# A change to a kernel

A Trainium2 kernel in raw Bass. Each change is traced through the code before it is run; then its result is given, and at the end why.

## The inputs

From the reference program:

~~~python
D_MODEL = 2048
BATCH = 1
SEQ = 256
DEPTH = 1
DEC_BATCH = 8
DEC_SEQ = 16
PAST_LEN = 128
CHUNK = 64
HEAD_DIM = 128
A_HEADS = 8
A_LEFT_CHUNKS = 8
A_WINDOW = A_LEFT_CHUNKS * CHUNK
REL_CLIP = 128
B_HEADS = 8
FOX_QBLOCK = 128
A_WIDTH = A_HEADS * HEAD_DIM
B_WIDTH = B_HEADS * HEAD_DIM
PEER_HEADS = 8
PEER_NKEYS = 128
PEER_EXPERTS = PEER_NKEYS * PEER_NKEYS
PEER_TOPK = 16
PEER_QDIM = 256
PEER_HALF = PEER_QDIM // 2
PEER_TOK_BLOCK = 64
FORGET_BIAS_INIT = 3.0
EPS = 1e-6
IN_SPLITS = (A_WIDTH, A_WIDTH, A_WIDTH, B_WIDTH, B_WIDTH, B_WIDTH, B_HEADS, D_MODEL, D_MODEL)
IN_WIDTH = sum(IN_SPLITS)
ATT_SCALE = HEAD_DIM ** -0.5
kernel_name = "hybrid_stream_chunkband_fox_peer_step"
_drawn_inputs = setup_inputs
def setup_inputs(seed: int = 0) -> dict:
    key = jax.random.key(seed)
    ks = jax.random.split(key, 24)
    nrm = lambda k, shape, scale: jax.random.normal(k, shape, jnp.float32) * scale
    la = min(A_WINDOW, PAST_LEN)
    return {
        "x_prompt": nrm(ks[0], (BATCH, SEQ, D_MODEL), 1.0),
        "x_sample": nrm(ks[1], (DEC_BATCH, DEC_SEQ, D_MODEL), 1.0),
        "cache_a_k": nrm(ks[2], (DEPTH, DEC_BATCH, la, A_HEADS, HEAD_DIM), 1.0),
        "cache_a_v": nrm(ks[3], (DEPTH, DEC_BATCH, la, A_HEADS, HEAD_DIM), 1.0),
        "cache_b_k": nrm(ks[4], (DEPTH, DEC_BATCH, PAST_LEN, B_HEADS, HEAD_DIM), 1.0),
        "cache_b_v": nrm(ks[5], (DEPTH, DEC_BATCH, PAST_LEN, B_HEADS, HEAD_DIM), 1.0),
        "cache_b_lf": jax.nn.log_sigmoid(FORGET_BIAS_INIT + nrm(ks[6], (DEPTH, DEC_BATCH, PAST_LEN, B_HEADS), 1.0)),
        "ln1": 1.0 + nrm(ks[7], (DEPTH, D_MODEL), 0.02),
        "w_in": nrm(ks[8], (DEPTH, D_MODEL, IN_WIDTH), D_MODEL ** -0.5),
        "b_f": FORGET_BIAS_INIT + nrm(ks[9], (DEPTH, B_HEADS), 0.5),
        "qn_a": 1.0 + nrm(ks[10], (DEPTH, HEAD_DIM), 0.02),
        "kn_a": 1.0 + nrm(ks[11], (DEPTH, HEAD_DIM), 0.02),
        "qn_b": 1.0 + nrm(ks[12], (DEPTH, HEAD_DIM), 0.02),
        "kn_b": 1.0 + nrm(ks[13], (DEPTH, HEAD_DIM), 0.02),
        "rel_bias": nrm(ks[14], (DEPTH, A_HEADS, 2 * REL_CLIP + 1), 0.1),
        "w_br_a": nrm(ks[15], (DEPTH, A_WIDTH, D_MODEL), A_WIDTH ** -0.5),
        "w_br_b": nrm(ks[16], (DEPTH, B_WIDTH, D_MODEL), B_WIDTH ** -0.5),
        "w_out": nrm(ks[17], (DEPTH, D_MODEL, D_MODEL), D_MODEL ** -0.5),
        "ln2": 1.0 + nrm(ks[18], (DEPTH, D_MODEL), 0.02),
        "w_pq": nrm(ks[19], (DEPTH, D_MODEL, PEER_HEADS * PEER_QDIM), D_MODEL ** -0.5),
        "sub_keys": nrm(ks[20], (DEPTH, 2, PEER_NKEYS, PEER_HALF), PEER_HALF ** -0.5),
        "peer_u": nrm(ks[21], (DEPTH, PEER_EXPERTS, D_MODEL), D_MODEL ** -0.5),
        "peer_v": nrm(ks[22], (DEPTH, PEER_EXPERTS, D_MODEL), PEER_HEADS ** -0.5),
    }
def setup_inputs(seed=0):
    import zlib
    import numpy as np
    out = dict(_drawn_inputs(seed))
    spreads = {}
    factors = {'ln1': 2.809, 'qn_a': 6.964, 'qn_b': 5.464, 'kn_b': 2.753, 'rel_bias': 3.186, 'ln2': 4.038}
    for name, (base, spread) in spreads.items():
        noise = np.random.default_rng([zlib.crc32(name.encode()), seed]).standard_normal(out[name].shape)
        drawn = base * np.exp(spread * noise) if base else spread * noise
        out[name] = __import__('jax').numpy.asarray(drawn.astype(out[name].dtype))
    for name, factor in factors.items():
        out[name] = (out[name] * factor).astype(out[name].dtype)
    return out
~~~

## The kernel

This version passes the check below. Parts that the changes do not touch are left out, as marked.

~~~python
from contextlib import ExitStack
import concourse.bass as bass
from concourse import mybir
F32 = mybir.dt.float32
U32 = mybir.dt.uint32
U8 = mybir.dt.uint8
ALU = mybir.AluOpType
ACT = mybir.ActivationFunctionType
AX = mybir.AxisListType.X
P = 128
D = 2048
KT = D // P
TT = 3
T = TT * P
CW = 512
HC = CW // P
NCH = D // CW
KP = 4
NP = KT // KP
HEADS = 8
GROUPS = HEADS // HC
# ... lines 22 to 47 left out
HEAD_SLOTS = SLOTS // NCH
# ... lines 49 to 54 left out
CHUNKS = 6 * GROUPS + 5 * NCH
GATES, OUT, PQ = 6 * GROUPS, 6 * GROUPS + 3 * NCH, 6 * GROUPS + 4 * NCH
class Count:
    def __init__(self, sem, by=1):
        self.sem, self.value, self.by = sem, 0, by
# ... lines 60 to 74 left out
class Front:
    def __init__(self, sem, name, tiles, chunk0, streams):
        self.tiles, self.n, self.tokens, self.chunk0, self.streams = tiles, len(tiles), len(tiles) * P, chunk0, streams
        self.v_bank = 1 if streams else 0
        self.blocks = 2 if streams else 3
        self.segments = [(0, 2)] if streams else [(0, 1), (1, 2)]
        self.own = slice(tiles[0], tiles[-1] + 1)
        self.x_loaded = sem(f"x_loaded_{name}")
        self.xT_loaded = sem(f"xT_loaded_{name}")
        self.x_squared = sem(f"x_squared_{name}")
        self.rstd_ready = sem(f"rstd_ready_{name}")
        self.f_done = sem(f"f_done_{name}")
        self.z_each = sem(f"z_each_{name}")
        self.z_ready = sem(f"z_ready_{name}")
        self.z_steps = sem(f"z_steps_{name}")
        self.lf_ready = sem(f"lf_ready_{name}")
        self.xT_scaled = sem(f"xT_scaled_{name}")
        self.proj_read = sem(f"proj_read_{name}")
        self.head_normed = sem(f"head_normed_{name}")
        self.turned = sem(f"turned_{name}")
        self.placed = sem(f"placed_{name}")
        self.lfb_ready = sem(f"lfb_ready_{name}")
        self.st_done = sem(f"st_done_{name}")
        self.st_copied = sem(f"st_copied_{name}")
        self.s_done = sem(f"s_done_{name}")
        self.biased = sem(f"biased_{name}")
        self.max_ready = sem(f"max_ready_{name}")
        self.exp_done = sem(f"exp_done_{name}")
        self.p_ready = sem(f"p_ready_{name}")
        self.pt_done = sem(f"pt_done_{name}")
# ... lines 105 to 111 stand in the diff
        self.m_placed = sem(f"m_placed_{name}")
        self.x_again = sem(f"x_again_{name}")
        self.h_ready = sem(f"h_ready_{name}")
        self.h_squared = sem(f"h_squared_{name}")
        self.xn2_ready = sem(f"xn2_ready_{name}")
        self.n_turned = sem(f"n_turned_{name}")
        self.n_placed = sem(f"n_placed_{name}")
        self.pq_read = sem(f"pq_read_{name}")
        self.pq_turned = sem(f"pq_turned_{name}")
        self.pq_placed = sem(f"pq_placed_{name}")
        self.key_done = sem(f"key_done_{name}")
        self.key_read = sem(f"key_read_{name}")
        self.k_stored = sem(f"k_stored_{name}")
        self.v_stored = sem(f"v_stored_{name}")
    def after(self, c, s=NP - 1):
        return NP * (self.chunk0 + c) + s + 1 + NP
class Experts:
    def __init__(self, sem, name, first, turns, urow, vrow):
        self.name, self.first, self.turns, self.urow, self.vrow = name, first, turns, urow, vrow
        self.u_loaded = [sem(f"u_loaded{n}_{name}") for n in range(len(urow))]
        self.v_loaded = [sem(f"v_loaded{n}_{name}") for n in range(len(vrow))]
        self.u_free = sem(f"u_free_{name}")
        self.v_free = sem(f"v_free_{name}")
        self.gelu_done = sem(f"gelu_done_{name}")
        self.acts_ready = sem(f"acts_ready_{name}")
        self.idx_now = sem(f"idx_now_{name}")
class Prompt:
    def __init__(self, sem, urow, vrow, dense, ES):
# ... lines 140 to 162 left out
def build(nc, a):
    with ExitStack() as ctx:
        def sb(name, shape, dt=F32):
            return ctx.enter_context(nc.sbuf_tensor(name, shape, dt))
        def sem(name):
            return ctx.enter_context(nc.semaphore(name))
        bigs = sb("bigs", [P, 8 * D])
        bigr = sb("bigr", [P, 9 * D])
# ... lines 171 to 178 left out
        wring = bigr[:, 0:4 * D].rearrange("p (a b c) -> p a b c", a=NP, b=KP)
        xTr = bigr[:, 4 * D:6 * D].rearrange("p (k n) -> p k n", k=KT)
        work = bigr[:, 6 * D:9 * D]
        stage = sb("stage", [P, 2, CW])
# ... lines 183 to 188 left out
        ident = sb("ident", [P, P])
# ... lines 190 to 192 left out
        clfb = fold[:, 13 * P:17 * P].rearrange("p (j b n) -> p j b n", j=HC, b=STREAMS)
# ... lines 194 to 203 left out
        hss = sb("hss", [P, 2, HC])
        hrs = sb("hrs", [P, 2, HC])
        hnw = sb("hnw", [P, 2, HC])
# ... lines 207 to 220 left out
        ps = ctx.enter_context(nc.psum_tensor("ps", [P, 8, CW], F32))
# ... lines 222 to 231 left out
        w_loaded = [sem(f"w_loaded{s}") for s in range(NP)]
# ... lines 233 to 251 left out
        S = Front(sem, "s", (2,), 0, True)
        R = Front(sem, "r", (0, 1), CHUNKS, False)
        def lay(F, xT, att, y, h, mixed, xn2, prob):
            F.xT, F.h = xT, h
            F.yT = y.rearrange("p (s j n) -> p s j n", s=2, j=HEADS)
            w = HC * F.tokens
            F.qT, F.kT = (att[:, i * w:(i + 1) * w].rearrange("p (j n) -> p j n", j=HC) for i in range(2))
            F.v = att[:, 2 * w:3 * w].rearrange("p (t c) -> p t c", t=F.n)
            F.lfb = att[:, 3 * w:4 * w].rearrange("p (t j n) -> p t j n", t=F.n, j=HC)
            F.mT = mixed[:, 0:KT * F.tokens].rearrange("p (k n) -> p k n", k=KT)
            F.gate = mixed[:, KT * F.tokens:KT * F.tokens + 2 * F.n * CW].rearrange("p (s t c) -> p s t c", s=2, t=F.n)
            F.xn2 = xn2
            F.pkeys = y.rearrange("p (t b n) -> p t b n", t=F.n, b=2 * PH)
            F.pqT = normed[:, 0:F.n, :].rearrange("p t c -> p (t c)").rearrange("p (j n) -> p j n", j=HC)
            F.prob, F.probT = (prob[:, i * 6 * P:i * 6 * P + 2 * F.blocks * P].rearrange("p (w n) -> p w n", w=2)
                               for i in range(2))
        lay(S, xTs, hs[:, :], yTs[:, :], hs[:, :].rearrange("p (t d) -> p t d", t=1), work,
            xn2s[:, :].rearrange("p (t d) -> p t d", t=1), pwork)
        lay(R, xTr, hr[:, :], yTr[:, :], hr[:, :].rearrange("p (t d) -> p t d", t=2), work,
            work[:, 0:2 * D].rearrange("p (t d) -> p t d", t=2), pwork)
        ckT = work[:, 0:2 * D].rearrange("p (j b n) -> p j b n", j=HC, b=STREAMS)
        cv = yTr[:, :].rearrange("p (j b n) -> p j b n", j=HC, b=STREAMS)
# ... lines 274 to 276 left out
        S.junk, R.junk = rows[:, 0, :], work[:, 0:D]
# ... lines 278 to 282 left out
        ER = Prompt(sem, [spare[:, 0:D], work[:, 2 * D:3 * D]] + ES.urow + ES.vrow + [wflat[:, n, :] for n in range(NP)],
# ... lines 284 to 286 left out
        hot_j = stage[:, :, :].rearrange("p b (q n) -> p b q n", q=QUAD)
        hot_i = normed[:, :, :].rearrange("p b (q n) -> p b q n", q=QUAD)
        early_j = [at.bitcast(U8).rearrange("p (b q n) -> p b q n", q=QUAD, n=P)[:, b, :, :]
                   for at in (stage[:, :, :].rearrange("p b c -> p (b c)"), spare[:, 2 * DC:]) for b in range(EARLY // 2)]
# ... lines 291 to 302 left out
        def _(sp):
            def chunk(n, pieces):
                for s, (w, k0, col) in enumerate(pieces):
                    sp.wait_ge(piece_done, NP * n + s + 1)
                    if not isinstance(n, int):
                        sp.sem_inc(sp_turn, 1)
                    src = w[k0 * P:(k0 + KP) * P, bass.ds(col, CW)].rearrange("(k p) c -> p k c", p=P)
                    sp.dma_start(wring[:, s, :, :], src).then_inc(w_loaded[s], 16)
            def full(w, col):
                return [(w, KP * s, col) for s in range(NP)]
            sp.dma_start(ln1s[:, :], a["ln1"]).then_inc(S.xT_loaded, 16)
            sp.dma_start(xTs[:, :, :], a["xTs"].rearrange("p (k n) -> p k n", k=KT)).then_inc(S.xT_loaded, 16)
            for F in (S, R):
                c0 = F.chunk0
                for G in range(2 * GROUPS):
                    br, g = G // GROUPS, G % GROUPS
                    for c in range(3):
                        chunk(c0 + 3 * G + c, full(a["w_in"], (3 * br + c) * WIDTH + g * CW))
                        if F is S and G == 0 and c == 0:
                            sp.dma_start(S.h, a["x"][2 * P:T, :].rearrange("(t p) d -> p t d", p=P)
                                         ).then_inc(S.x_loaded, 16)
                with sp.Fori(0, NCH) as i:
                    n = i * 3 + (c0 + GATES)
                    chunk(n, full(a["w_in"], GCOL + i * CW))
                    chunk(n + 1, full(a["w_in"], GCOL + D + i * CW))
                    chunk(n + 2, [(a["w_br_a"], 0, i * CW), (a["w_br_a"], KP, i * CW),
                                  (a["w_br_b"], 0, i * CW), (a["w_br_b"], KP, i * CW)])
# ... lines 330 to 333 left out
                with sp.Fori(0, NCH) as i:
                    chunk(i + (c0 + OUT), full(a["w_out"], i * CW))
                with sp.Fori(0, NCH) as i:
                    chunk(i + (c0 + PQ), full(a["w_pq"], i * CW))
# ... lines 338 to 350 left out
            for t in range(2):
                sp.wait_ge(ER.y_summed, 2 * (t + 1))
                sp.wait_ge(ER.v_free, SLOTS * (t + 1))
                sp.dma_start(a["y"][t * P:(t + 1) * P, :], R.h[:, t, :]).then_inc(y_stored, 16)
            sp.wait_ge(y_stored, 16 * TT)
        @block.gpsimd
        def _(pool):
# ... lines 358 to 373 left out
            link(pool.memset(ident[:, :], 0.0))
            link(select(ident[:, :], ALU.not_equal, 0, [[-1, P]], 1, 1.0))
# ... lines 376 to 393 left out
            pool.wait_ge(piece_done, NP + 3)
# ... lines 395 to 397 left out
            def load_caches(G):
                half = HC * STREAMS * P
                lo = (G % GROUPS) * half
                k, w = (("ckT_a", "cv_a"), ("ckT_b", "cv_b"))[G // GROUPS]
                for sm, dst, src, used in ((cache_loaded[0], ckT, a[k], S.st_done), (cache_loaded[1], cv, a[w], S.y_done)):
                    if G:
                        pool.wait_ge(used, HC * G)
                    elif used is S.y_done:
                        pool.wait_ge(piece_done, 3 * NP)
                    pool.dma_start(dst, src[:, lo:lo + half].rearrange("p (j b n) -> p j b n", j=HC, b=STREAMS)
# ... lines 408 to 413 left out
            for G in range(2 * GROUPS):
                if G:
                    load_caches(G)
                if G == 1:
                    pool.dma_start(R.h, a["x"][0:2 * P, :].rearrange("(t p) d -> p t d", p=P)).then_inc(R.x_loaded, 16)
                if G == 3:
                    pool.dma_start(ln2b, a["ln2"].partition_broadcast(P)).then_inc(ln2_loaded, 16)
                if G == 2:
                    pool.dma_start(xTr[:, :, :], a["xTr"].rearrange("p (k n) -> p k n", k=KT)).then_inc(R.xT_loaded, 16)
                br, cols = "ab"[G // GROUPS], slice((G % GROUPS) * CW, (G % GROUPS + 1) * CW)
                pool.wait_ge(S.head_normed, 2 * G + 2)
                pool.dma_start(a[f"k_{br}"][2 * P:T, cols], normed[:, 0, :]).then_inc(S.k_stored, 16)
                pool.wait_ge(S.proj_read, 3 * G + 3)
                pool.dma_start(a[f"v_{br}"][2 * P:T, cols], S.v[:, 0, :]).then_inc(S.v_stored, 16)
            pool.wait_ge(S.h_ready, NCH)
# ... lines 429 to 436 left out
            def gather(E, table, row, loaded, free, count, col):
                pool.wait_ge(free, count)
                pool.sem_inc(pool_turn, 1)
                pool.indirect_dma_start(row, None, table[:, :], bass.IndirectOffsetOnAxis(ap=col, axis=0)
                                        ).then_inc(loaded, 16)
            def turn(E, tau, at, first=False):
                if not first:
                    pool.wait_ge(E.u_free, tau * TURN)
                    pool.sem_inc(pool_turn, 1)
                pool.tensor_copy(idxnow[:, at, :], eidx_s[:, bass.ds(tau * TURN, TURN)]).then_inc(E.idx_now, 1)
# ... lines 447 to 461 left out
            pool.wait_ge(picked, NCH)
# ... lines 463 to 467 left out
            for k in range(2 * SLOTS):
                t, s = divmod(k, SLOTS)
                if s % HEAD_SLOTS == 0:
                    pool.wait_ge(picked, NCH * (t + 1) + s // HEAD_SLOTS + 1)
# ... lines 472 to 476 left out
                elif t and u >= UBUF[0] and s < UBUF[1]:
                    pool.wait_ge(piece_done, R.after(PQ + NCH - 1, s - 2))
                elif k >= UBUF[0]:
                    pool.wait_ge(ER.u_free, last_dot(u, k) + 1)
                pool.indirect_dma_start(ER.urow[u], None, a["peer_u"][:, :],
                                        bass.IndirectOffsetOnAxis(ap=eidx[t][:, s:s + 1], axis=0)
                                        ).then_inc(ER.u_loaded[u], 16)
            halves = a["peer_v"].rearrange("n (h d) -> (n h) d", h=2)
            for k in range(2 * SLOTS):
# ... lines 486 to 490 left out
                pool.indirect_dma_start(ER.vrow[k % VBUF], None, halves,
                                        bass.IndirectOffsetOnAxis(ap=hidx[:, t, s:s + 1], axis=0)
                                        ).then_inc(ER.v_loaded[k % VBUF], 16)
            pool.wait_ge(S.k_stored, 16 * 2 * GROUPS)
            pool.wait_ge(R.k_stored, 16 * 2 * GROUPS * 2)
            pool.wait_ge(lf_stored, 16)
        @block.tensor
        def _(pe):
            mm = pe.matmul
            sk = dict(skip_group_check=True)
            pe.sem_inc(piece_done, NP)
            def part(F, n, s, src, k0, bank, kt=KT):
                pe.wait_ge(w_loaded[s], (n + 1) * 16)
                for k in range(KP):
                    for t in range(F.n):
                        last = mm(ps[:, bank + t, :], src[:, k0 + k, t * P:(t + 1) * P], wring[:, s, k, :],
                                  start=(k0 + k == 0), stop=(k0 + k == kt - 1))
                last.then_inc(piece_done, 1)
            def chunk(F, n, src, bank):
                for s in range(NP):
                    part(F, n, s, src, KP * s, bank)
            def turn_tiles(F, u0, ready, done, read, src):
                for t in range(F.n):
# ... lines 514 to 517 left out
                    for j in range(HC):
                        last = pe.transpose(ps[:, 6 + u % 2, j * P:(j + 1) * P], src(t)[:, j * P:(j + 1) * P],
                                            ident[:, :])
                    last.then_inc(done, 1)
            def group(F, G, fill):
                br, H0, n, c0 = G // GROUPS, HC * G, F.n, F.chunk0
                if G == 0:
                    chunk(F, c0 + 3 * G, F.xT, 0)
                    chunk(F, c0 + 3 * G + 1, F.xT, 2)
                if not F.streams:
                    pe.wait_ge(F.proj_read, 3 * n * G + n)
                part(F, c0 + 3 * G + 2, 0, F.xT, 0, F.v_bank)
                part(F, c0 + 3 * G + 2, 1, F.xT, KP, F.v_bank)
# ... lines 531 to 538 left out
                part(F, c0 + 3 * G + 2, 2, F.xT, 2 * KP, F.v_bank)
                part(F, c0 + 3 * G + 2, 3, F.xT, 3 * KP, F.v_bank)
# ... lines 541 to 550 left out
                def cached_scores(j):
                    if H0 + j:
                        pe.wait_ge(F.st_copied, H0 + j)
                    out = ps[:, 3, 0:P]
# ... lines 555 to 560 left out
                def scores(j):
# ... lines 562 to 564 left out
                    A = ps[:, 4 + j % 2, :]
# ... lines 566 to 578 left out
                    if F.streams:
                        pe.wait_ge(F.st_copied, H + 1)
                        last = mm(A[:, 0:P], cst[:, j % 2, :], ident[:, :], start=False, stop=True, **sk)
                    elif last is None:
                        last = mm(A[:, 3 * P:3 * P + 1], ident[:, :], ident[:, 0:1], start=False, stop=True, **sk)
                    last.then_inc(F.s_done, 1)
                def turn_probs(j):
# ... lines 586 to 589 left out
                    for m in range(F.blocks):
                        last = pe.transpose(ps[:, 6, m * P:(m + 1) * P], F.prob[:, j % 2, m * P:(m + 1) * P],
                                            ident[:, :])
                    last.then_inc(F.pt_done, 1)
                def values(j):
# ... lines 595 to 598 left out
                    Y = ps[:, 7, :]
# ... lines 600 to 623 left out
                for j in range(HC):
                    turn_probs(j)
                    if j + 2 < HC:
                        if F.streams:
                            cached_scores(j + 2)
                    fill()
                    values(j)
                    if j + 2 < HC:
                        scores(j + 2)
                        fill()
            def forget_gate(F):
                pe.wait_ge(small_loaded, 16 * 8)
                pe.wait_ge(F.biased, HC)
                for t in range(F.n):
                    col = (F.tiles[0] + t) * HEADS
                    for k in range(KT):
                        last = mm(ps[:, 5, col:col + HEADS], F.xT[:, k, t * P:(t + 1) * P], wf[:, k, :],
                                  start=(k == 0), stop=(k == KT - 1))
                last.then_inc(F.f_done, 1)
            def front(F):
                n, c0 = F.n, F.chunk0
                pe.wait_ge(F.xT_scaled, 1)
                for G in range(2 * GROUPS):
                    pieces = iter([(c, s) for c in range(2) for s in range(NP)])
                    def fill():
                        c, s = next(pieces)
                        part(F, c0 + 3 * (G + 1) + c, s, F.xT, KP * s, 2 * c)
                    group(F, G, fill)
# ... lines 652 to 664 stand in the diff
                    part(F, i * 3 + (g0 + 2), 1, F.yT[:, 0, :, :], KP, 0, HEADS)
# ... lines 666 to 682 stand in the diff
                        pe.wait_ge(F.h_ready, u + 1)
                        if u >= 2:
                            pe.wait_ge(F.n_placed, u - 1)
                        for j in range(HC):
                            last = pe.transpose(ps[:, 6 + u % 2, j * P:(j + 1) * P], stage[:, t, j * P:(j + 1) * P],
                                                ident[:, :])
                        last.then_inc(F.n_turned, 1)
# ... lines 690 to 696 stand in the diff
                def keys(i):
                    for t in range(n):
                        u = n * i + t
                        pe.wait_ge(F.pq_placed, u + 1)
                        if u >= 2:
                            pe.wait_ge(F.key_read, u - 1)
                        for j in range(HC):
                            last = mm(ps[:, 4 + u % 2, j * P:(j + 1) * P], F.pqT[:, j, t * P:(t + 1) * P],
                                      subT[:, j % 2, :], start=(j == 0), stop=True, **sk)
                        last.then_inc(F.key_done, 1)
                def turn_pq(i):
                    turn_tiles(F, n * i, F.pq_read, F.pq_turned, F.pq_placed, lambda t: stage[:, t, :])
                for i in range(NCH):
                    if i >= 2:
                        pe.wait_ge(F.pq_read, n * (i - 1))
                    for s in range(NP):
                        if i and s == 1:
                            turn_pq(i - 1)
                        if i and s == 3:
                            keys(i - 1)
                        if i == 0:
                            if s == NP // 2:
                                turn_h(NCH - 1)
                            pe.wait_ge(F.n_placed, n * (s + 1))
                        part(F, c0 + PQ + i, s, F.xT, KP * s, 2 * (i % 2))
                turn_pq(NCH - 1)
                keys(NCH - 1)
            def turn_pair(t):
                pe.wait_ge(picked, NCH * (t + 2))
                for n in range(2):
                    last = pe.transpose(ps[:, 6, (2 * t + n) * P:(2 * t + n + 1) * P], pair[:, t, n, :], ident[:, :])
                last.then_inc(ER.pair_turned, 1)
            def turn_acts(t):
                pe.wait_ge(ER.acts_ready, t + 1)
                pe.transpose(ps[:, 7, t * P:(t + 1) * P], gates[t], ident[:, :]).then_inc(ER.act_turned, 1)
            def scatter(t):
                for q in range(QUADS):
# ... lines 734 to 739 left out
                    for n in range(QUAD):
                        last = mm(ps[:, 4 + b, n * P:(n + 1) * P], hot_a[t][:, b, n, :], hot_i[:, b, n, :],
                                  start=(n == 0), stop=True, **sk)
                    last.then_inc(ER.g_done, 1)
            def dense():
                pe.wait_ge(ER.g_placed, 2 * QUADS)
                for i in range(P):
                    b = i % VD
                    pe.wait_ge(ER.d_loaded[b], 16 * (i // VD + 1))
                    for t in range(2):
                        for c in range(2):
                            last = mm(ps[:, 2 * t + c, :], table[t][:, i, :], ER.dense[b][:, c * CW:(c + 1) * CW],
                                      start=(i == 0), stop=(i == P - 1))
                    last.then_inc(ER.d_done, 1)
            front(S)
            front(R)
# ... lines 756 to 761 left out
        def _(act):
# ... lines 763 to 772 left out
            act.sem_inc(S.m_placed, S.n)
            act.sem_inc(R.m_placed, R.n)
            def prepare(F):
                act.wait_ge(F.x_loaded, 16)
                for t in range(F.n):
                    act.activation(S.junk, F.h[:, t, :], ACT.Square,
# ... lines 779 to 790 left out
            def front(F, experts):
                n, t0 = F.n, F.tiles[0]
                def blocks(bank):
                    return ps[:, bank, :].rearrange("p (j n) -> p j n", j=HC)
                def place(u0, dst, turned, placed):
                    for t in range(n):
                        act.wait_ge(turned, u0 + t + 1)
                        act.activation(dst[:, :, t * P:(t + 1) * P], blocks(6 + (u0 + t) % 2), ACT.Copy
# ... lines 799 to 801 left out
                for G in range(2 * GROUPS):
                    H0, br, cols = HC * G, "ab"[G // GROUPS], slice((G % GROUPS) * CW, (G % GROUPS + 1) * CW)
                    for c in range(2):
                        act.wait_ge(piece_done, F.after(3 * G + c))
                        for t in range(n):
# ... lines 807 to 809 left out
                            act.activation(stage[:, t, :], ps[:, 2 * c + t, :], ACT.Copy, scale=scale(t)
# ... lines 811 to 821 left out
                    for t in range(n):
                        act.activation(F.v[:, t, :], ps[:, F.v_bank + t, :], ACT.Copy, scale=scale(t)).then_inc(F.proj_read, 1)
                    place(2 * n * G + n, F.kT, F.turned, F.placed)
                    if not F.streams:
                        act.wait_ge(F.head_normed, 2 * n * (G + 1))
                        act.wait_ge(F.proj_read, 3 * n * (G + 1))
                        for t in range(n):
                            rows_ = slice((t0 + t) * P, (t0 + t + 1) * P)
                            if G == 2 and t == 0:
                                act.wait_ge(S.lf_ready, 1)
                                act.wait_ge(R.lf_ready, 1)
# ... lines 833 to 836 left out
                    def copy_cached(j):
                        if F.streams:
                            act.wait_ge(F.st_done, H0 + j + 1)
                            act.activation(cst[:, j % 2, :], ps[:, 3, 0:P], ACT.Copy).then_inc(F.st_copied, 1)
                    def exps(j):
                        act.wait_ge(F.max_ready, H0 + j + 1)
                        for w, (m, k) in enumerate(F.segments):
                            x = F.prob[:, j % 2, m * P:(m + k) * P]
                            last = act.activation(x, x, ACT.Exp, bias=nmax[:, j % 2, w:w + 1],
                                                  accum_out=rowsum[:, j % 2, w:w + 1])
                        last.then_inc(F.exp_done, 1)
                    def copy_probs(j):
                        act.wait_ge(F.pt_done, H0 + j + 1)
                        act.activation(F.probT[:, j % 2, :], ps[:, 6, 0:F.blocks * P], ACT.Copy
                                       ).then_inc(F.pt_copied, 1)
                    def copy_y(j):
                        H = H0 + j
                        act.wait_ge(F.y_done, H + 1)
                        act.activation(F.yT[:, H // HEADS, H % HEADS, :], ps[:, 7, 0:F.tokens], ACT.Copy
                                       ).then_inc(F.y_copied, 1)
                    if G == 1:
                        log_sigmoid(F)
                    experts(HALVES[G][1])
                    copy_cached(0)
                    copy_cached(1)
                    exps(0)
                    exps(1)
                    for j in range(HC):
                        copy_probs(j)
                        if j + 2 < HC:
                            copy_cached(j + 2)
                        copy_y(j)
                        if j + 2 < HC:
                            experts(HALVES[G][2 + j])
# ... lines 871 to 890 stand in the diff
                        act.wait_ge(F.n_turned, u + 1)
                        act.activation(F.xT[:, i * HC:(i + 1) * HC, t * P:(t + 1) * P], blocks(6 + u % 2), ACT.Copy
                                       ).then_inc(F.n_placed, 1)
                for i in range(NCH):
                    if i:
                        place_h(i - 1)
                    if i < NCH - 1:
                        experts(OUT_HALVES[i])
                act.wait_ge(F.h_ready, n * NCH)
                for t in range(n):
                    act.activation(F.junk, F.h[:, t, :], ACT.Square, accum_out=ssq[:, 1, t0 + t:t0 + t + 1]
                                   ).then_inc(F.h_squared, 1)
                    act.wait_ge(F.h_squared, t + 1)
                root(rstd[:, 1, t0:t0 + n])
                place_h(NCH - 1)
                def place_query(i):
                    for t in range(n):
                        u = n * i + t
                        act.wait_ge(F.pq_turned, u + 1)
                        if i:
                            act.wait_ge(F.key_done, n * i)
                        act.activation(F.pqT[:, :, t * P:(t + 1) * P], blocks(6 + u % 2), ACT.Copy
                                       ).then_inc(F.pq_placed, 1)
                def read_keys(i):
                    for t in range(n):
                        u = n * i + t
                        act.wait_ge(F.key_done, u + 1)
                        act.activation(F.pkeys[:, t, i * HC:(i + 1) * HC, :], blocks(4 + u % 2), ACT.Copy
                                       ).then_inc(F.key_read, 1)
                act.wait_ge(F.k_stored, 16 * 2 * GROUPS * n)
                for i in range(NCH):
                    act.wait_ge(piece_done, F.after(PQ + i))
                    for t in range(n):
# ... lines 924 to 926 left out
                        act.activation(stage[:, t, :], ps[:, 2 * (i % 2) + t, :], ACT.Copy,
                                       scale=rstd[:, 1, t0 + t:t0 + t + 1]).then_inc(F.pq_read, 1)
                    if i == 0:
                        experts(OUT_HALVES[NCH - 1])
# ... lines 931 to 937 left out
            prepare(S)
            front(S, lambda *_: None)
# ... lines 940 to 946 left out
            front(R, stream_turns)
            gate_exps(1)
            def place_pair(t):
                act.wait_ge(ER.pair_turned, t + 1)
                act.activation(pairT[t], ps[:, 6, 2 * t * P:(2 * t + 2) * P].rearrange("p (n t) -> p n t", n=2),
                               ACT.Copy).then_inc(ER.pair_placed, 1)
# ... lines 953 to 969 left out
            def scaled(t, q):
# ... lines 971 to 975 left out
                for n in range(QUAD):
                    last = act.activation(hot_a[t][:, g % 2, n, :], hot[:, n, :], ACT.Copy,
# ... lines 978 to 990 left out
            def prompt_gelu(t):
# ... lines 992 to 994 left out
                act.activation(ractT[:, t, :], ps[:, 7, t * P:(t + 1) * P], ACT.Copy).then_inc(ER.act_placed, 1)
                act.wait_ge(ER.act_placed, t + 1)
            def place_table(t, q):
                g = QUADS * t + q
                act.wait_ge(ER.g_done, g + 1)
                act.activation(table[t][:, :, q * QUAD:(q + 1) * QUAD],
                               ps[:, 4 + g % 2, :].rearrange("p (t i) -> p i t", t=QUAD), ACT.Copy
# ... lines 1002 to 1018 left out
            act.wait_ge(ER.pair_placed, 2)
            early_distances(0)
            for q in range(EARLY):
                if q + 1 < EARLY:
                    early_distances(q + 1)
                early_hot(q)
            prompt_gelu(1)
            scaled(1, 0)
            for q in range(QUADS):
                if q + 1 < QUADS:
                    scaled(1, q + 1)
                place_table(1, q)
        @block.vector
        def _(dve):
            order, roots = Count(dve_order), Count(root_done)
            def step(ins):
                order.inc(ins)
            def settle():
                dve.wait_ge(dve_order, order.value)
            def link(ins):
                step(ins)
                settle()
            def root(dst, src, work_, width):
                link(dve.tensor_scalar(src, src, 1.0 / width, EPS, ALU.mult, ALU.add))
                dve.reciprocal(dst, src).then_inc(ss_ready, 1)
                roots.value += 1
                dve.wait_ge(root_done, roots.value)
                link(dve.tensor_tensor(work_, dst, dst, ALU.mult))
# ... lines 1047 to 1054 stand in the diff
                    last = dve.tensor_scalar(F.xT[:, k, :], F.xT[:, k, :], ln1s[:, k:k + 1], None, ALU.mult)
                last.then_inc(F.xT_scaled, 1)
                if F is S:
                    dve.wait_ge(small_loaded, 16 * 8)
                    for c in (0, 2):
                        link(dve.tensor_scalar(gains[:, c, :], gains[:, c, :], ATT_SCALE, None, ALU.mult))
                dve.wait_ge(F.x_squared, F.n)
                root(rstd[:, 0, F.own], ssq[:, 0, F.own], nwork[:, F.own], D)
                dve.sem_inc(F.rstd_ready, 1)
            def forget_gate(F):
                dve.wait_ge(F.f_done, 1)
                for t in F.tiles:
                    dve.scalar_tensor_tensor(lfw[:, 0, t, :], ps[:, 5, t * HEADS:(t + 1) * HEADS],
                                             rstd[:, 0, t:t + 1], bfs[:, :], ALU.mult, ALU.add).then_inc(F.z_each, 1)
                dve.wait_ge(F.z_each, F.n)
                dve.sem_inc(F.z_ready, 1)
                dve.wait_ge(F.z_steps, 3)
                dve.scalar_tensor_tensor(lf[:, F.own, :], lfw[:, 0, F.own, :], 0.0, lfw[:, 1, F.own, :], ALU.min,
                                         ALU.subtract).then_inc(F.lf_ready, 1)
            def front(F, experts, between=None):
                n, t0 = F.n, F.tiles[0]
                for G in range(2 * GROUPS):
                    br, g, H0 = G // GROUPS, G % GROUPS, HC * G
                    for c in range(2):
                        for t in range(n):
                            dve.wait_ge(F.proj_read, 3 * n * G + n * c + t + 1)
                            if c:
                                dve.wait_ge(F.turned, 2 * n * G + t + 1)
# ... lines 1083 to 1085 left out
                            elif F is R:
                                dve.wait_ge(S.key_done, NCH)
                            link(dve.tensor_tensor(normed[:, t, :], stage[:, t, :], stage[:, t, :], ALU.mult))
                            link(dve.tensor_reduce(hss[:, t, :], normed[:, t, :].rearrange("p (j n) -> p j n", j=HC),
                                                   AX, ALU.add))
                        root(hrs[:, 0:n, :], hss[:, 0:n, :], hnw[:, 0:n, :], P)
                        for t in range(n):
                            for j in range(HC):
                                blk = slice(j * P, (j + 1) * P)
                                last = dve.scalar_tensor_tensor(normed[:, t, blk], stage[:, t, blk],
# ... lines 1096 to 1098 left out
                        if c and br:
                            dve.wait_ge(F.lf_ready, 1)
                            for j in range(HC):
                                h = HC * g + j
# ... lines 1103 to 1112 left out
                    def bias(j):
                        H, h = H0 + j, HC * g + j
# ... lines 1115 to 1117 left out
                        A, X = ps[:, 4 + j % 2, :], F.prob[:, j % 2, :]
# ... lines 1119 to 1149 left out
                        last.then_inc(F.p_ready, 1)
                    if G == 1:
                        forget_gate(F)
                    bias(0)
                    bias(1)
                    norm(0)
                    norm(1)
                    experts(HALVES[G][2])
                    bias(2)
                    norm(2)
                    experts(HALVES[G][3])
                    bias(3)
                    norm(3)
                    experts(HALVES[G][4])
                    if F is S and G == 2:
                        prepare(R)
                for i in range(NCH):
                    experts(PASS_HALVES[i][0])
                    for s in range(2):
                        dve.wait_ge(piece_done, i * (3 * NP) + F.after(GATES + 2, 2 * s + 1))
                        for t in range(n):
                            dve.tensor_tensor(F.gate[:, s, t, :], ps[:, 2 * s + t, :], F.gate[:, s, t, :], ALU.mult
                                              ).then_inc(F.prod_ready, 1)
                        if s == 0:
                            experts(PASS_HALVES[i][1])
                    for t in range(n):
                        dve.wait_ge(F.prod_ready, i * (2 * n) + 2 * n)
# ... lines 1177 to 1183 stand in the diff
                    dve.wait_ge(piece_done, F.after(OUT + i))
                    for t in range(n):
                        ht = F.h[:, t, i * CW:(i + 1) * CW]
                        step(dve.tensor_tensor(ht, ps[:, 2 * (i % 2) + t, :], ht, ALU.add))
                    settle()
                    dve.wait_ge(ln2_loaded, 16)
                    for t in range(n):
                        if i:
                            dve.wait_ge(F.n_turned, n * (i - 1) + t + 1)
                        cols = slice(i * CW, (i + 1) * CW)
                        dve.tensor_tensor(stage[:, t, :], F.h[:, t, cols], ln2b[:, cols], ALU.mult).then_inc(F.h_ready, 1)
                    if i < NCH - 1:
                        experts(OUT_HALVES[i])
                dve.wait_ge(F.h_squared, n)
                root(rstd[:, 1, t0:t0 + n], ssq[:, 1, t0:t0 + n], nwork[:, t0:t0 + n], D)
                dve.sem_inc(F.rstd_ready, 1)
                experts(OUT_HALVES[NCH - 1])
                for t in range(n):
                    dve.scalar_tensor_tensor(F.xn2[:, t, :], F.h[:, t, :], rstd[:, 1, t0 + t:t0 + t + 1], ln2b,
                                             ALU.mult, ALU.mult).then_inc(F.xn2_ready, 1)
                for i in range(NCH):
                    experts(QUERY_HALVES[i], between if i else None)
            def top8(value, index, work_, half):
                both = list(zip(value, index, work_))
                lo = 8 * half
                for v_, _, w in both:
                    step(dve.max(v_[:, lo:lo + 8], w))
                settle()
# ... lines 1212 to 1218 left out
            def pick(F, k, scratch, parts):
# ... lines 1220 to 1224 left out
                def keys(half, lo, hi):
                    def run():
                        r = range(lo, hi)
                        if half == 0:
                            dve.wait_ge(F.key_read, F.n * (lo // HC) + t - F.tiles[0] + 1)
# ... lines 1230 to 1285 left out
                def name(i):
                    def run():
# ... lines 1288 to 1296 left out
                        dve.wait_ge(picked, NCH * k + i + 1)
# ... lines 1298 to 1309 left out
            def expert_acts(E, tau):
                dve.wait_ge(E.gelu_done, tau)
                dve.wait_ge(E.v_free, tau * TURN + (len(E.vrow) - TURN))
                dve.tensor_tensor(acts[:, :], gelu[:, :], gates_s[:, bass.ds(tau * TURN - TURN, TURN)],
# ... lines 1314 to 1338 left out
            prepare(S)
            front(S, lambda *_: None)
            dve.wait_ge(made, CONSTS)
            streams_place = Place()
            def stream_turns(halves, between=None):
                for tau, half in streams_place.next(halves):
                    expert_turn(ES, tau, S.xn2[:, 0, :], S.h[:, 0, :], first=streams_place.first(tau),
                                slots=range(half * TURN // 2, (half + 1) * TURN // 2), between=between)
            NU, NV = len(ES.urow), len(ES.vrow)
            dve.sem_inc(ES.u_free, NU)
            dve.sem_inc(ES.v_free, NV // 2)
            stages = pick(S, 0, work[:, D:D + DC], NCH)
            for i in range(NCH):
# ... lines 1352 to 1355 left out
            dve.sem_inc(ES.v_free, NV - NV // 2)
            stages = pick(R, 1, spare[:, D:D + DC], NCH)
# ... lines 1358 to 1360 left out
            front(R, stream_turns, pick_steps)
            assert TURNS == streams_place.turns
            last_rows(ES, TURNS, S.h[:, 0, :], pick_steps)
            finish_first = stages.pop()
            def dot(k):
# ... lines 1366 to 1368 left out
                dve.scalar_tensor_tensor(ER.urow[u], ER.urow[u], 1.0, R.xn2[:, t, :], ALU.mult, ALU.mult,
# ... lines 1370 to 1384 left out
            def add_half(k):
                t, s = divmod(k, SLOTS)
                v = k % VBUF
                h = R.h[:, t, DC:D]
# ... lines 1389 to 1393 left out
            stages += pick(R, 2, spare[:, D:D + DC], NCH)
# ... lines 1395 to 1418 left out
            for t in range(2):
                for c in range(2):
                    ht = R.h[:, t, c * CW:(c + 1) * CW]
                    dve.tensor_tensor(ht, ps[:, 2 * t + c, :], ht, ALU.add).then_inc(ER.y_summed, 1)
def kernel(x_prompt, x_sample, cache_a_k, cache_a_v, cache_b_k, cache_b_v, cache_b_lf, ln1, w_in, b_f,
# ... lines 1424 to 1471 left out
    S = TT * P - P
    def prompt(z, *rest):
        return z[:S].reshape(1, 1, S, *rest)
    def sample(z, *rest):
        return z[S:].reshape(1, STREAMS, SQ, *rest)
    hd = (HEADS, P)
    return (got["y"][:S].reshape(1, S, D), got["y"][S:].reshape(STREAMS, SQ, D),
# ... lines 1479 to 1481 left out
~~~

## The check

Each version is built for the chip and then run in the instruction-level simulator with its race detector on. The run must end, and the outputs must be finite and agree with the reference within bounds. A version can fail by a data race, a semaphore race, a deadlock, NaN or inf, wrong values, a read of memory that it has not written, or a refusal by the build. The simulator fills memory that was never written with NaN and refuses most reads of bytes that still belong to an earlier tile. The race detector takes semaphore waits and drains, with what follows from them, as order. Queue order serves between TensorE's matmuls and transposes, except in the row-tile case below; on another engine it does not order a compute instruction's write after an earlier compute instruction's read, whatever the distance. It also counts as data races, when nothing orders them, two engines on one PSUM bank and 32-partition quadrant, reads included; two matmuls from different row tiles of one tiling mode into one bank and quadrant; and two Pool instructions in which different Q7 cores both read or both write the same 16 partitions, the cores being counted from each operand's start partition. A wait on an engine's compute instruction covers its earlier compute instructions. Most reads of SBUF or PSUM bytes last written under another tensor's name are refused, padding included.

## Change 1, to the kernel above

~~~diff
--- before.py
+++ after.py
@@ -105,7 +105,6 @@
         self.pt_copied = sem(f"pt_copied_{name}")
         self.y_done = sem(f"y_done_{name}")
         self.y_copied = sem(f"y_copied_{name}")
-        self.mix_read = sem(f"mix_read_{name}")
         self.prod_ready = sem(f"prod_ready_{name}")
         self.mixed = sem(f"mixed_{name}")
         self.m_turned = sem(f"m_turned_{name}")
@@ -652,13 +651,22 @@
                     assert next(pieces, None) is None
                 pe.wait_ge(F.y_copied, 2 * HEADS)
                 pe.wait_ge(F.pt_copied, 2 * HEADS)
+                def turn_m(i):
+                    for t in range(n):
+                        pe.wait_ge(F.mixed, i * n + (t + 1))
+                        pe.wait_ge(F.m_placed, i * n + (t + 1))
+                        for j in range(HC):
+                            last = pe.transpose(ps[:, 6 + t % 2, j * P:(j + 1) * P], stage[:, t, j * P:(j + 1) * P],
+                                                ident[:, :])
+                        last.then_inc(F.m_turned, 1)
                 def gates_and_branches(i, filled=False):
                     g0 = c0 + GATES
                     read = 3 * n * 2 * GROUPS
                     if not filled:
-                        pe.wait_ge(F.mix_read, i * (2 * n) + n)
+                        pe.wait_ge(F.prod_ready, i * (2 * n) - n)
                         chunk(F, i * 3 + g0, F.xT, 0)
-                        pe.wait_ge(F.mix_read, i * (2 * n) + 2 * n)
+                        turn_m(i - 1)
+                        pe.wait_ge(F.prod_ready, i * (2 * n))
                         chunk(F, i * 3 + (g0 + 1), F.xT, 2)
                     pe.wait_ge(F.proj_read, i * (2 * n) + (read + n))
                     part(F, i * 3 + (g0 + 2), 0, F.yT[:, 0, :, :], 0, 0, HEADS)
@@ -666,17 +674,9 @@
                     pe.wait_ge(F.proj_read, i * (2 * n) + (read + 2 * n))
                     part(F, i * 3 + (g0 + 2), 2, F.yT[:, 1, :, :], 0, 2, HEADS)
                     part(F, i * 3 + (g0 + 2), 3, F.yT[:, 1, :, :], KP, 2, HEADS)
-                    for t in range(n):
-                        pe.wait_ge(F.mixed, i * n + t + 1)
-                        pe.wait_ge(F.m_placed, i * n + t + 1)
-                        for j in range(HC):
-                            last = pe.transpose(ps[:, 6 + t % 2, j * P:(j + 1) * P], stage[:, t, j * P:(j + 1) * P],
-                                                ident[:, :])
-                        last.then_inc(F.m_turned, 1)
                 gates_and_branches(0, True)
                 with pe.Fori(1, NCH) as i:
                     gates_and_branches(i)
-                pe.wait_ge(F.m_placed, n * NCH + n)
                 def turn_h(i):
                     for t in range(n):
                         u = n * i + t
@@ -690,7 +690,14 @@
                 for i in range(NCH):
                     if i >= 2:
                         pe.wait_ge(F.h_ready, n * (i - 1))
-                    chunk(F, c0 + OUT + i, F.mT, 2 * (i % 2))
+                    else:
+                        pe.wait_ge(F.prod_ready, 2 * n * NCH - (1 - i) * n)
+                    for s in range(NP):
+                        if i == 0 and s == NP - 2:
+                            turn_m(NCH - 1)
+                        if i == 0:
+                            pe.wait_ge(F.m_placed, n * (s + 2))
+                        part(F, c0 + OUT + i, s, F.mT, KP * s, 2 * (i % 2))
                     if i:
                         turn_h(i - 1)
                 pe.wait_ge(F.h_ready, n * (NCH - 1))
@@ -871,20 +878,25 @@
                             exps(j + 2)
                     if F is S and G == 2:
                         prepare(R)
+                def place_m(i):
+                    for t in range(n):
+                        act.wait_ge(F.m_turned, i * n + t + 1)
+                        act.activation(F.mT[:, i * HC:(i + 1) * HC, t * P:(t + 1) * P], blocks(6 + t % 2), ACT.Copy
+                                       ).then_inc(F.m_placed, 1)
                 for i in range(NCH):
                     for s in range(2):
                         act.wait_ge(piece_done, i * (3 * NP) + F.after(GATES + s))
-                        act.wait_ge(F.mix_read, i * (2 * n) + n * (s + 1))
+                        if i and s == 0:
+                            act.wait_ge(F.mixed, i * n)
                         for t in range(n):
                             act.activation(F.gate[:, s, t, :], ps[:, 2 * s + t, :], ACT.Sigmoid, scale=scale(t)
                                            ).then_inc(F.proj_read, 1)
+                        if i and s == 0:
+                            place_m(i - 1)
                         experts((PASS_HALVES[i][0] + s) // 2)
                     experts(PASS_HALVES[i][1])
-                    for t in range(n):
-                        act.wait_ge(F.m_turned, i * n + t + 1)
-                        act.activation(F.mT[:, bass.ds(i * HC, HC), t * P:(t + 1) * P], blocks(6 + t % 2), ACT.Copy
-                                       ).then_inc(F.m_placed, 1)
                     experts(PASS_HALVES[i][2])
+                place_m(NCH - 1)
                 def place_h(i):
                     for t in range(n):
                         u = n * i + t
@@ -1047,8 +1059,6 @@
                 link(dve.tensor_tensor(work_, work_, src, ALU.mult))
                 link(dve.tensor_scalar(work_, work_, -0.5, 1.5, ALU.mult, ALU.add))
                 link(dve.tensor_tensor(dst, dst, work_, ALU.mult))
-            dve.sem_inc(S.mix_read, 2 * S.n)
-            dve.sem_inc(R.mix_read, 2 * R.n)
             def prepare(F):
                 dve.wait_ge(F.xT_loaded, 32 if F is S else 16)
                 for k in range(KT):
@@ -1177,7 +1187,6 @@
                         dve.wait_ge(F.m_placed, i * n + t + 1)
                         dve.tensor_tensor(stage[:, t, :], F.gate[:, 0, t, :], F.gate[:, 1, t, :], ALU.add
                                           ).then_inc(F.mixed, 1)
-                    dve.sem_inc(F.mix_read, 2 * n)
                     experts(PASS_HALVES[i][2])
                 dve.wait_ge(F.x_again, 16)
                 for i in range(NCH):
~~~

### Trace

1. The diff, in order.
 - `Front`: semaphore `mix_read` removed.
 - PE: new `turn_m(i)` (banks 6 and 7, `stage`, `mixed`, `m_placed`, `m_turned`). In `gates_and_branches`, the `mix_read` waits become `prod_ready` waits, and `turn_m(i - 1)` sits between the two gate chunks.
 - PE: the transposes at the end of each pass are removed, and so is the wait `m_placed >= n*NCH + n`.
 - PE output projection: `prod_ready` waits for i = 0 and 1. Chunk 0 is split into parts with `m_placed` waits, and `turn_m(3)` precedes part 2.
 - ACT: `place_m`, run one pass late. The `mix_read` waits become one wait on `mixed`, and `place_m(3)` follows the loop.
 - DVE: all `mix_read` increments are removed.

2. Is each removed `mix_read` wait on PE replaced by a wait of the right size? DVE raises `prod_ready` n times for s=0 and n times for s=1 in each pass. Gate chunk 0 of pass i writes bank 0 (and 1 for R). Its last reader is the s=0 product of pass i-1, which completes at (i-1)\*2n + n = 2ni - n, the new wait. Gate chunk 1 writes bank 2 (and 3), whose readers finish at 2ni, again the new wait. With R (n=2) at i=1 these are 2 and 4; at i=3 they are 10 and 12. The ACT reads of the same banks came earlier, since the branch parts wait on `proj_read`. Pass 0 goes through `filled=True` and needs neither. This closes.

3. Can ACT overwrite `F.gate` while DVE still reads it? The adds of pass i-1 read both halves and raise `mixed`, which reaches i\*n after them. ACT executes `act.wait_ge(F.mixed, i * n)` at s=0, before both sigmoid groups of pass i. The s=1 write follows on the same engine, after that wait. For i=0 no add has run. The DVE product into `F.gate` follows `piece_done` of branch parts that PE issued after `proj_read`, so the sigmoid is finished. Closed.

4. Is `stage` safe with the transposes delayed? DVE's add of pass i, tile t, waits `m_placed >= i*n + t + 1`. ACT seeds `m_placed` with n, so this value means tile t of `place_m(i-1)` is complete. That follows `m_turned`, which follows the PE read of `stage[:, t]`. For R, pass 1, the counts are 3 and 4: seed 2 plus the two placements of pass 0. In pass 3 they are 7 and 8. After the loop, DVE writes `stage` for `h_ready` following `piece_done` of OUT chunk 0. Its part 3 was issued after `m_placed >= 5n`, so `turn_m(3)` has been read and placed. Closed.

5. Banks 6 and 7. `turn_m(i)` waits `m_placed >= i*n + t + 1`, so the ACT copy from bank 6+t of pass i-1 is done before the overwrite. Attention's uses end with the `y_copied` and `pt_copied` waits before pass 0. R uses bank 6 for t=0 and bank 7 for t=1, so an ACT copy from one bank may run beside a PE write to the other; the Trainium skill's PSUM page makes a collision a matter of bank and quadrant, and these are different banks. Was the deleted `m_placed >= n*NCH + n` needed by `turn_h(0)`, which has no placement wait for u = 0 and 1? The new loop at i=0, s=3 waits `n*(3+2) = 5n`, the same number, and `turn_h(0)` comes at i=1. Closed.

6. Does the projection read each `mT` block after it is written? Part s reads blocks 4s to 4s+3, and `place_m(s)` writes 4s to 4s+3 because HC = KP = 4. After `place_m(s)`, `m_placed` is n + (s+1)n = n(s+2), exactly the wait. s=0 asks 2n, s=1 asks 3n, s=2 asks 4n, s=3 asks 5n. `turn_m(3)` stands before part 2, so it is issued before the wait for 5n. Chunks 1 to 3 follow in PE order after all blocks are placed.

7. Projection banks. Chunk 0 goes to bank 0 and waits 8n - n = 7n: pass 3's s=0 products done. Chunk 1 goes to bank 2 and waits 8n: all products done. Chunk 2 waits `h_ready >= n`, chunk 3 waits 2n; each follows the `settle()` after the h additions that read those banks. Part order and `piece_done` counts are unchanged, so SP's weight ring sees the same sequence.

8. Is there a cycle? Take i=1. PE waits for s=0 products, runs gate 0, then waits `mixed >= t+1`. DVE's add of pass 0 needs products and the seed of `m_placed` only. PE transposes. ACT meanwhile waits `piece_done` for gate 0 and `mixed >= n`, runs sigmoid, then waits `m_turned`, which PE supplies without needing the ACT result. PE runs gate 1, and its branch parts wait `proj_read`, which ACT has raised for s=0 and raises for s=1. At i=2, `turn_m(1)` needs the pass 1 add, which needs `place_m(0)`, done in ACT's pass 1. At i=3 the same holds with `place_m(1)`. At the end the pass 3 add needs `place_m(2)` from ACT's pass 3; PE then transposes and ACT's final `place_m(3)` supplies 5n.

9. Could the R expert calls close a cycle? They now precede `place_m(3)` on ACT through `experts(PASS_HALVES[3][2])`, and DVE stops for `piece_done` of OUT 0 after its own `experts(PASS_HALVES[3][2])`. DVE issues these after its add and before that wait, so the matching work is available. ACT's first call splits `PASS_HALVES[i][0]` into two parts whose sum is that number, so the cumulative half counts match at the end of a pass. The bodies and the table are left out, so parity inside them cannot be counted. At passes 0 to 2 ACT already had to finish the same calls before supplying DVE's next sigmoid. At pass i ACT's `place_m(i-1)` depends on the add of i-1.

10. Other users of the regions. `R.mT` is `work[0:2D]`, shared with `R.xn2` and `R.junk`; both are written after all `h_ready` steps or OUT chunks, hence after the PE reads. `S.mT` shares `work[0:D]` with `ckT`, and its writes only moved later. `R.gate` shares `work[2D:3D]` with an expert row. Some of the gather's guards are in left-out lines. A guard on an early OUT part would no longer imply the final add, but no printed line shows such a guard. `F.xT` is overwritten by `place_h` only after `n_turned`, which comes after every gate chunk on PE.

11. New forms. `turn_m(i - 1)` gives waits such as `(i-1)*n + (t+1)`, at i=1 equal to t+1, never negative. The transposes use static banks and slices inside the PE loop. ACT's loop is a Python `range`, so a fixed `i * HC:(i + 1) * HC` slice is proper. All printed uses of `mix_read` are removed. The transposes write PSUM from SBUF and ACT reads PSUM, both legal.

12. Weighing. Banks, `stage`, gates and `mT` each have an exact replacement count, and the handshake runs through all four passes. The riskiest new access is OUT chunk 0 reading `mT` before the last block exists; `pe.wait_ge(F.m_placed, n * (s + 2))` closes it. What remains is in the left-out expert schedule and gather guards. The forecast is that the version passes.

Verdict before the run: it passes the check (chance of passing: 88 in 100).

### Result

The version passed the check. It also gave the right result on a Trainium2 chip.

## Why change 1 passed

A near version failed with a data race:

~~~text
RaceCondition: Single-core race (core 0)
WRITE(bigr) without proper synchronization with prior op READ(bigr) which is DVE instruction #251, but this WRITE is only synchronized with DVE instructions through #250.
Prior Instruction I-9713 : DVE TensorTensor wait:S[m_placed_s]>=1 out=[dt.float32@stage_set:[[1024, 128], [1, 512]]] in=[dt.float32@bigr_set+14336:[[18432, 128], [1, 512]], dt.float32@bigr_set+14848:[[18432, 128], [1, 512]]] op=AluOpType.add  update:S[mixed_s]++1
[cut]
~~~

From that version to this one:

~~~diff
--- before.py
+++ after.py
@@ -106,5 +106,4 @@
         self.y_done = sem(f"y_done_{name}")
         self.y_copied = sem(f"y_copied_{name}")
-        self.mix_read = sem(f"mix_read_{name}")
         self.prod_ready = sem(f"prod_ready_{name}")
         self.mixed = sem(f"mixed_{name}")
@@ -888,5 +887,6 @@
                     for s in range(2):
                         act.wait_ge(piece_done, i * (3 * NP) + F.after(GATES + s))
-                        act.wait_ge(F.mix_read, i * (2 * n) + n * (s + 1))
+                        if i and s == 0:
+                            act.wait_ge(F.mixed, i * n)
                         for t in range(n):
                             act.activation(F.gate[:, s, t, :], ps[:, 2 * s + t, :], ACT.Sigmoid, scale=scale(t)
@@ -1060,6 +1060,4 @@
                 link(dve.tensor_scalar(work_, work_, -0.5, 1.5, ALU.mult, ALU.add))
                 link(dve.tensor_tensor(dst, dst, work_, ALU.mult))
-            dve.sem_inc(S.mix_read, 2 * S.n)
-            dve.sem_inc(R.mix_read, 2 * R.n)
             def prepare(F):
                 dve.wait_ge(F.xT_loaded, 32 if F is S else 16)
@@ -1190,5 +1188,4 @@
                         dve.tensor_tensor(stage[:, t, :], F.gate[:, 0, t, :], F.gate[:, 1, t, :], ALU.add
                                           ).then_inc(F.mixed, 1)
-                    dve.sem_inc(F.mix_read, 2 * n)
                     experts(PASS_HALVES[i][2])
                 dve.wait_ge(F.x_again, 16)
~~~

The easiest break was the gate buffer. Before the change, ACT waited for `m_turned` at the end of each pass. The transposes behind that count had waited for `mixed`, so DVE's adds were complete before the next sigmoid.

The change moves the placement one pass later, after the s=0 sigmoid, so that protection is gone. `act.wait_ge(F.mixed, i * n)` replaces it, and `mixed` is raised by the add itself. For S at i=1 it asks 1, and for R it asks 2, which covers every tile's add of pass 0.

The near version kept the `mix_read` wait, raised by a bare `dve.sem_inc(F.mix_read, 2 * n)` after the adds. Its message names the DVE add of S waiting for `m_placed_s>=1`, which is pass 0. The add reads `bigr` at 14336 and 14848, the two halves of `S.gate`. The write was ordered only through #250, while the add is #251. The writer is not named; likely it is the sigmoid of pass 1, s=0.

The deciding rule is in the Trainium skill's PSUM page: a sequencer increment can fire after earlier instructions are dispatched but not complete, whereas an increment attached to the engine instruction marks completion. The message agrees.

The trace in hindsight. The forecast was right. Step 3 decided it: `mixed` is raised by the adds and reaches i\*n before ACT rewrites the gates. It did not say that the old `mix_read` increment was no completion signal for the adds. Recounted: PE's waits are 2ni - n and 2ni, the projection's are 7n and 8n, and part s asks n(s+2), ending at 5n. `S.gate` starts at 12288 + 2048 = 14336. Steps 9 and 10 left the expert bodies, the halves table and the row guards open, since those lines are left out; the pass in the simulator and the right result on the chip settle those doubts for this version.

To carry over. When a consumer's wait is moved later in a software pipeline, check which buffer reuse it ordered by the way. The remaining wait should prove the last reading instruction complete, for example by an increment attached to it; a separate `sem_inc` behind it, with no wait or drain between, does not.
